# A change to a kernel

A Trainium2 kernel in Tile for eight cores. Each change is traced through the code before it is run; then its result is given, and at the end why.

## The inputs

From the reference program:

~~~python
D_MODEL = 1024
BATCH = 1
SEQ = 512
DEPTH = 2
N_A_LAYERS = DEPTH // 2
N_B_LAYERS = DEPTH - N_A_LAYERS
GDN_HEADS = 8
GDN_DK = 128
GDN_DV = 128
GDN_QK_WIDTH = GDN_HEADS * GDN_DK
GDN_V_WIDTH = GDN_HEADS * GDN_DV
GDN_CONV = 4
GDN_CHUNK = 64
GDN_IN_WIDTH = 2 * GDN_QK_WIDTH + 2 * GDN_V_WIDTH + 2 * GDN_HEADS
FOX_HEADS = 16
FOX_HD = 64
FOX_WIDTH = FOX_HEADS * FOX_HD
FOX_QBLOCK = 128
KV_WIDTH = 2 * FOX_WIDTH + FOX_HEADS
D_FF = int(math.ceil(8 * D_MODEL / 3 / 256) * 256)
RMS_EPS = 1e-6
kernel_name = "yoco_gdn_fox_hybrid"
_drawn_inputs = setup_float32
def setup_float32(seed: int = 0) -> dict:
    key = jax.random.key(0)
    ks = jax.random.split(key, 20)
    f32 = jnp.float32
    def w(k, shape, fan_in):
        return jax.random.normal(k, shape, f32) * (fan_in ** -0.5)
    def gain(k, shape):
        return 1.0 + 0.1 * jax.random.normal(k, shape, f32)
    x = jax.random.normal(ks[0], (BATCH, SEQ, D_MODEL), f32)
    a_init = jax.random.uniform(ks[9], (N_A_LAYERS, GDN_HEADS), f32, 1.0, 16.0)
    dt = jnp.exp(jax.random.uniform(ks[10], (N_A_LAYERS, GDN_HEADS), f32, math.log(1e-3), math.log(0.1)))
    return {
        "x": x,
        "pre_mix_norm": gain(ks[1], (DEPTH, D_MODEL)),
        "post_mix_norm": gain(ks[2], (DEPTH, D_MODEL)),
        "pre_ffn_norm": gain(ks[3], (DEPTH, D_MODEL)),
        "post_ffn_norm": gain(ks[4], (DEPTH, D_MODEL)),
        "w_ffn_in": w(ks[5], (DEPTH, D_MODEL, 2 * D_FF), D_MODEL),
        "w_ffn_out": w(ks[6], (DEPTH, D_FF, D_MODEL), D_FF),
        "gdn_w_in": w(ks[7], (N_A_LAYERS, D_MODEL, GDN_IN_WIDTH), D_MODEL),
        "gdn_conv": w(ks[8], (N_A_LAYERS, GDN_CONV, 2 * GDN_QK_WIDTH + GDN_V_WIDTH), GDN_CONV),
        "gdn_a_log": jnp.log(a_init),
        "gdn_dt_bias": dt + jnp.log(-jnp.expm1(-dt)),
        "gdn_out_norm": gain(ks[11], (N_A_LAYERS, GDN_DV)),
        "gdn_w_out": w(ks[12], (N_A_LAYERS, GDN_V_WIDTH, D_MODEL), GDN_V_WIDTH),
        "kv_norm": gain(ks[13], (D_MODEL,)),
        "w_kv": w(ks[14], (D_MODEL, KV_WIDTH), D_MODEL),
        "b_forget": 2.0 + 0.5 * jax.random.normal(ks[15], (FOX_HEADS,), f32),
        "fox_w_q": w(ks[16], (N_B_LAYERS, D_MODEL, FOX_WIDTH), D_MODEL),
        "fox_w_o": w(ks[17], (N_B_LAYERS, FOX_WIDTH, D_MODEL), FOX_WIDTH),
    }
def setup_float32(seed=0):
    import zlib
    import numpy as np
    out = dict(_drawn_inputs(seed))
    spreads = {}
    factors = {}
    for name, (base, spread) in spreads.items():
        noise = np.random.default_rng([zlib.crc32(name.encode()), seed]).standard_normal(out[name].shape)
        drawn = base * np.exp(spread * noise) if base else spread * noise
        out[name] = __import__('jax').numpy.asarray(drawn.astype(out[name].dtype))
    for name, factor in factors.items():
        out[name] = (out[name] * factor).astype(out[name].dtype)
    return out
def setup_inputs():
    return {k: jnp.asarray(v).astype(jnp.bfloat16) for k, v in setup_float32(0).items()}
~~~

## The kernel

This version passes the check below. Parts that the changes do not touch are left out, as marked.

~~~python
import math
import ml_dtypes
import numpy as np
import concourse.bass as bass
from concourse import mybir
CORES = [list(range(8))]
ALU = mybir.AluOpType
DepClass = mybir.DependencyClass
ACTF = mybir.ActivationFunctionType
AX = mybir.AxisListType.X
BF = mybir.dt.bfloat16
F32 = mybir.dt.float32
EPS = 1e-6
NEG = -1e30
LEVELS = [1, 2, 4, 8, 16, 32, 64]
FT = [(0, 128), (128, 128), (256, 96)]
def input_shard_spec():
    eight = ("core_a", "core_b", "hbm")
    return {
        "w_ffn_out": (None, eight, None),
        "gdn_a_log": (None, eight),
        "gdn_dt_bias": (None, eight),
        "b_forget": (eight,),
    }
def _constants():
    a = np.arange(128)[:, None]
    b = np.arange(128)[None, :]
    cols = [np.where(b > a, -NEG, 0.0), np.where(a > b, NEG, 0.0)]
    for s in LEVELS:
        n = np.arange(64)[None, :] // s
        cols.append(np.where((a // (2 * s) == n) & ((a // s) % 2 == 1), -1.0, 0.0))
    cols.append(np.where(a == 2 * np.arange(64)[None, :], -1.0, 0.0))
    cols.append((a <= b) * 1.0)
    return np.eye(128).astype(ml_dtypes.bfloat16), np.concatenate(cols, axis=1).astype(ml_dtypes.bfloat16)
def kernel(tc, ins, outs):
    nc = tc.nc
    out = outs[0]
    PE, V, S, G, Q = nc.tensor, nc.vector, nc.scalar, nc.gpsimd, nc.sync
# ... lines 39 to 41 left out
    NB = cb_np.shape[1]
    with tc.sbuf_pool(name="sb", bufs=1) as pool, tc.sbuf_pool(name="wk", bufs=2) as work, tc.sbuf_pool(name="one", bufs=1) as one, tc.psum_pool(name="pa", bufs=4) as pa, tc.psum_pool(name="pb", bufs=4) as pb:
        def sb(name, shape, dt=BF):
            return pool.tile(shape, dt, name=name)
        def wk(tag, shape, dt=BF):
            return work.tile(shape, dt, name=tag, tag=tag)
        turn = [0]
        def bank(which=None, bf=False):
            if which is None:
                which = turn[0]
                turn[0] ^= 1
            shape, dt = ([128, 1024], BF) if bf else ([128, 512], F32)
            return (pb.tile(shape, dt, name="psb", tag="psb") if which else pa.tile(shape, dt, name="psa", tag="psa"))
        def bankb(which=None):
            return bank(which, True)
        xs = wk("hg", [128, 4, 1024])
# ... lines 58 to 61 left out
        ident = identt[:]
# ... lines 63 to 67 left out
        def load_w(j):
            Q.dma_start(out=wqkvz[:, :, j * 128:(j + 1) * 128], in_=win[:, :, bass.ds(pid * 128 + j * 1024, 128)])
# ... lines 70 to 83 left out
        maskB = cb[:, 128:256]
# ... lines 85 to 97 left out
        wout = one.tile([128, 8, 1024], BF, name="wout", tag="wo")
# ... lines 99 to 120 left out
        def order(after, before, cls=DepClass.NoSync):
            tc.add_manual_dep(after.ins, before.ins.name, mybir.DependencyInfo(cls, mybir.DependencyReason.DATA), reason="order")
        acts, tables = [], []
        def act(*a, **kw):
            i = S.activation(*a, **kw)
            if tables:
                order(i, tables[-1])
            acts.append(i)
            return i
        def table(name):
            t = S.preload_act_table_set(name)
            for i in acts:
                order(t, i)
            if tables:
                order(t, tables[-1])
            acts.clear()
            tables.append(t)
        LNEXP, SILU = "natural_log_exp_and_others", "silu_and_others"
# ... lines 139 to 142 left out
        eps = epst[:, 0:1]
        onesb_t = sb("onesb", [128, 128])
        V.memset(onesb_t[:], 1.0)
        onesb = onesb_t[:]
# ... lines 147 to 152 left out
        def nbc(i):
            return normf[:, i * 8:i * 8 + 8].unsqueeze(2).to_broadcast([128, 8, 64])
        PRE_MIX, POST_MIX, PRE_FFN, POST_FFN, KVN = 0, 2, 4, 6, 8
        def v3(t):
            return t[:].rearrange("p (k t) -> p k t", k=8)
        def ch(i):
            return slice(i * 128, (i + 1) * 128)
        def all_gather(dst, src, pattern="R p k t -> S p k (R t)"):
            with tc.collective(replica_groups=CORES, shared_outs=[dst], sems=1) as cc:
                (s,) = cc.sems
                inc = cc.remote_dma_broadcast_einops(dst, src, remote_sem=s, repeat=pattern)
                cc.wait_inc(s, inc, acquire=[dst])
        def all_to_all(dst, src):
            with tc.collective(replica_groups=CORES, shared_outs=[dst], sems=1) as cc:
                (s,) = cc.sems
                inc = cc.remote_dma_broadcast_einops(dst, src, remote_sem=s, rearrange="R p S f -> S p R f")
                cc.wait_inc(s, inc, acquire=[dst])
        def tok3(ap):
            return ap.rearrange("p (r t) -> p r t", r=8)
        def half(t, s, which):
            return t.rearrange("p (n two s) -> p n two s", two=2, s=s)[:, :, which, :]
        def ns(ap, s):
            return ap.rearrange("p (n s) -> p n s", s=s)
        def bc128(c):
            return c.to_broadcast([128, 128])
        def colb(c):
            return c.unsqueeze(2).to_broadcast([128, 4, 128])
        zz = sb("zz", [128, 512])
# ... lines 181 to 185 left out
        def warm(n):
            for _ in range(n):
                w_ = bank(1)
                PE.matmul(w_[:], zz[:, 0:128], zz[:], start=True, stop=True)
        manual = tc.manual_schedule(engines={mybir.EngineType.PE, mybir.EngineType.Activation, mybir.EngineType.DVE})
        manual.__enter__()
        junk = [one.tile([128, 512], BF, name="junk%d" % i, tag="fs%d" % (3 + i)) for i in range(2)]
        hA = wk("hg", [128, 8, 512])
        ssx = sb("ssx", [128, 4, 4], F32)
        identft = sb("identf", [128, 128], F32)
        identf = identft[:]
        V.tensor_copy(identf, ident)
        T = [sb("T%d" % i, [128, 256]) for i in range(2)]
        X = [sb("X%d" % i, [128, 256]) for i in range(2)]
        for i in range(2):
            for t in (T, X):
                G.tensor_copy(t[i][:].rearrange("p (i c) -> p i c", i=2), ident.unsqueeze(1).to_broadcast([128, 2, 128]))
        def stats_a(b):
            act(junk[0][:], xs[:, b, 0:512], ACTF.Square, accum_out=ssx[:, 0, b:b + 1])
        def stats_v(b, i=1):
            c_ = slice(512 * i, 512 * i + 512)
            V.tensor_tensor_reduce(junk[1][:], xs[:, b, c_], xs[:, b, c_], 1.0, 0.0, ALU.mult, ALU.add, ssx[:, i, b:b + 1])
        def stats(b):
            stats_a(b)
            stats_v(b)
        def evac_v(hf, tps):
            for k in range(4):
                V.tensor_scalar(hA[:, k, hf * 256:hf * 256 + 256], tps[0][:, k * 256:k * 256 + 256], normf[:, k:k + 1], None, ALU.mult)
        def evac_a(hf, tps):
            for k in range(4, 8):
                act(hA[:, k, hf * 256:hf * 256 + 256], tps[1][:, (k - 4) * 256:(k - 3) * 256], ACTF.Copy, scale=normf[:, k:k + 1])
        warm(5)
        tps0 = [bankb(0) for _ in range(2)]
        tps1 = [bankb(0) for _ in range(2)]
        def xpose_b(b, tps):
            for k in range(8):
                c0 = (k % 4) * 256 + (b % 2) * 128
                PE.transpose(tps[k // 4][:, c0:c0 + 128], xs[:, b, ch(k)], ident)
        rr = ssx[:, 2, :]
        def rscale(hf):
            h_ = slice(2 * hf, 2 * hf + 2)
            V.tensor_tensor(rr[:, h_], ssx[:, 0, h_], ssx[:, 1, h_], ALU.add)
        def rexp(hf):
            h_ = slice(2 * hf, 2 * hf + 2)
            act(rr[:, h_], rr[:, h_], ACTF.Ln, bias=eps, scale=1.0 / 1024)
            act(rr[:, h_], rr[:, h_], ACTF.Exp, scale=-0.5)
        def rrow(hf):
            p_ = bank(1)
            for i in range(2):
                PE.matmul(p_[:, ch(i)], bc128(rr[:, 2 * hf + i:2 * hf + i + 1]), identf, start=True, stop=True)
            return p_
        rsb = sb("rsb", [128, 512], F32)
        hs = [slice(0, 256), slice(256, 512)]
        xpose_b(0, tps0)
        stats(0)
        nps = bankb(1)
        PE.transpose(nps[:, 0:16], rows[0:16, :], ident[0:16, 0:16])
        V.tensor_copy(normf[:, 0:16], nps[:, 0:16])
        xpose_b(1, tps0)
# ... lines 245 to 253 left out
        stats_v(2, 0)
        act(rsb[:, hs[0]], rs0[:, 0:256], ACTF.Copy)
        cps_ = bankb(1)
        PE.transpose(cps_[:, 0:13], rowc[0:13, :], ident[0:13, 0:13])
        ctf = sb("ctf", [128, 13], F32)
        act(ctf[:], cps_[:, 0:13], ACTF.Copy)
        evac_a(1, tps1)
        kps = [bank(0), bank(0)]
        def kproj(hf):
            for k in range(8):
                PE.matmul(kps[hf][:, 0:256], wqkvz[:, k, ch(1)], hA[:, k, hs[hf]], start=(k == 0), stop=(k == 7))
        ba = bank(1)
        def bamm(js):
            for j in js:
                for k in range(8):
                    PE.matmul(ba[:, 2 * j:2 * j + 2], hA[:, k, ch(j)], wba[:, k, :], start=(k == 0), stop=(k == 7))
        kproj(0)
        bamm((0, 1))
        onf = ctf[:, 12:13]
        cdiag = sb("cdiag", [128, 12, 128])
        for j in (4, 5, 6, 7, 8, 9, 10, 11):
            G.tensor_scalar(cdiag[:, j, :], ident, ctf[:, j:j + 1], None, ALU.mult)
        trif = sb("trif", [128, 128], F32)
        G.tensor_copy(trif[:], trib)
        tri = trif[:]
        for j in (0, 1, 2, 3):
            G.tensor_scalar(cdiag[:, j, :], ident, ctf[:, j:j + 1], None, ALU.mult)
        V.tensor_tensor(cpad[:, 1, 3:259], kps[0][:, 0:256], rsb[:, hs[0]], ALU.mult)
        stats_v(2, 1)
        stats(3)
# ... lines 284 to 288 left out
        V.tensor_copy(gsf[:, 0:2], gsc[:])
        act(gsf[:, 2:3], gsf[:, 0:1], ACTF.Exp)
        nega, dtb = gsf[:, 2:3], gsf[:, 1:2]
        bav = ba[:, 0:8].rearrange("p (j c) -> p c j", c=2)
# ... lines 293 to 295 left out
        spb, spa = sm[:, 2, :], sm[:, 3, :]
        g, lnb, beta, nG, eG, ekd, egl, be, Gc, Gb = [sm[:, i, :] for i in range(6, 16)]
        sg_ = {}
        def conv(j, which):
            p_ = bank(which)
            for i in range(4):
                PE.matmul(p_[:], cdiag[:, 4 * j + i, :], cpad[:, j, i:i + 512], start=(i == 0), stop=(i == 3))
            return p_
        def convh(hf):
            p_ = bank(0)
            for i in range(4):
                PE.matmul(p_[:, 0:256], cdiag[:, 4 + i, :], cpad[:, 1, i + 256 * hf:i + 256 * hf + 256], start=(i == 0), stop=(i == 3))
            return p_
        def sig1(src, n, w=512):
            sg_[n] = (wk("sg_e", [128, 512], F32)[:, 0:w], wk("sg_s", [128, 512])[:, 0:w])
            act(sg_[n][0], src, ACTF.Exp, scale=-1.0)
        def sig2(n):
            act(sg_[n][0], sg_[n][0], ACTF.Ln, bias=1.0)
        def sig3(n):
            act(sg_[n][1], sg_[n][0], ACTF.Exp, scale=-1.0)
            return sg_[n][1]
        ck = sb("cv1", [128, 512])
        kT = sb("kT", [128, 512])
        sqk = wk("sq", [128, 512])
        rnk = wk("rn", [128, 512])
        lnr = wk("lnr", [128, 512], F32)
        U = sb("U", [128, 512])
        decTb = sb("decTb", [128, 512])
        def kmul(hf, cv):
            V.tensor_tensor(ck[:, hs[hf]], cv[:, 0:256], sg_["k%d" % hf][1], ALU.mult)
            V.tensor_tensor(sqk[:, hs[hf]], ck[:, hs[hf]], ck[:, hs[hf]], ALU.mult)
        def knorm_pe(hf):
            p_ = bank(0)
            PE.matmul(p_[:, 0:256], onesb, sqk[:, hs[hf]], start=True, stop=True)
            return p_
        def knorm(hf, p_):
            act(lnr[:, hs[hf]], p_[:, 0:256], ACTF.Ln, bias=eps)
            act(rnk[:, hs[hf]], lnr[:, hs[hf]], ACTF.Exp, scale=-0.5)
        def kfin(hf):
            V.tensor_tensor(kT[:, hs[hf]], ck[:, hs[hf]], rnk[:, hs[hf]], ALU.mult)
        def kk_pe(hf):
            p_ = bank(0)
            for i in range(2):
                c_ = ch(2 * hf + i)
                PE.matmul(p_[:, ch(i)], kT[:, c_], kT[:, c_], start=True, stop=True)
            return p_
        def u_of(hf, p_):
            V.tensor_tensor(U[:, hs[hf]], p_[:, 0:256], decTb[:, hs[hf]], ALU.mult)
        def grow_pe(src, hf, which):
            p_ = bank(which)
            for i in range(2):
                PE.matmul(p_[:, ch(i)], bc128(src[:, 2 * hf + i:2 * hf + i + 1]), identf, start=True, stop=False)
                PE.matmul(p_[:, ch(i)], ident, maskB, start=False, stop=True)
            return p_
        def dec_of(dst, p_, hf):
            for i in range(2):
                act(dst[:, ch(2 * hf + i)], p_[:, ch(i)], ACTF.Exp, bias=nG[:, 2 * hf + i:2 * hf + i + 1])
        def proj(j, which):
            p_ = bank(which)
            def mms(ks):
                for k in ks:
                    PE.matmul(p_[:], wqkvz[:, k, ch(j)], hA[:, k, :], start=(k == 0), stop=(k == 7))
            return p_, mms
# ... lines 359 to 362 left out
        sig1(cv0[:, 0:256], "k0", 256)
        V.tensor_tensor(vv, bav, rr.unsqueeze(1).to_broadcast([128, 2, 4]), ALU.mult)
        V.tensor_scalar(vv[:, 0, :], vv[:, 0, :], -1.0, None, ALU.mult)
        V.tensor_scalar(vv[:, 1, :], vv[:, 1, :], dtb, None, ALU.add)
        act(sp2, vv, ACTF.Abs)
        act(rsb[:, hs[1]], rs1[:, 0:256], ACTF.Copy)
        act(sp2, sp2, ACTF.Exp, scale=-1.0)
        V.tensor_tensor(cpad[:, 1, 259:515], kps[1][:, 0:256], rsb[:, hs[1]], ALU.mult)
        sig2("k0")
        act(sp2, sp2, ACTF.Ln, bias=1.0)
        sig3("k0")
        V.scalar_tensor_tensor(sp2, vv, 0.0, sp2, ALU.max, ALU.add)
# ... lines 375 to 387 left out
        V.tensor_scalar(nG, gps[:, 0:4], -1.0, None, ALU.mult)
        V.tensor_copy(Gc, gps[:, 0:4])
        gb0 = grow_pe(Gb, 0, 1)
        knorm(0, kn0)
# ... lines 392 to 394 left out
        kmul(1, cv1)
        dec_of(decTb, gb0, 0)
        h = {}
        h["qp"] = proj(0, 1)
# ... lines 399 to 402 left out
        u_of(0, kk0)
        dec_of(decTb, gb1, 1)
        knorm(1, kn1)
        wps = {}
        def stepA_pe(li, j):
            s = LEVELS[li]
            wp = wps[j] = bank(0)
            for i in range(2):
                r_ = half(ident if s == 1 else T[j][:, ch(i)], s, 0)
                PE.matmul(ns(wp[:, i * 64:(i + 1) * 64], s), U[:, ch(2 * j + i)], r_, start=True, stop=True)
        def stepA_dve(li, j):
            s = LEVELS[li]
            wp = wps[j]
            if s == 1:
                w1 = w1s[j] = wk("w1", [128, 128])
                V.tensor_tensor(w1[:].rearrange("p (i c) -> p i c", i=2), wp[:, 0:128].rearrange("p (i c) -> p i c", i=2),
                                lmask[0].unsqueeze(1).to_broadcast([128, 2, 64]), ALU.mult)
                return
            V.tensor_tensor(half(Ws[j][li - 1][:], s, 0).rearrange("p (i n) s -> p i n s", i=2), wp[:, 0:128].rearrange("p (i n s) -> p i n s", i=2, s=s),
                            ns(lmask[li], s).unsqueeze(1).to_broadcast([128, 2, 64 // s, s]), ALU.mult)
        def stepX1(j):
            x1 = wk("x1", [128, 128])
            G.tensor_tensor(x1[:].rearrange("p (i c) -> p i c", i=2), half(U[:, 256 * j:256 * j + 256], 1, 1).rearrange("p (i n) o -> p i (n o)", i=2),
                            m1t.unsqueeze(1).to_broadcast([128, 2, 64]), ALU.mult)
            G.tensor_tensor(half(X[j][:], 1, 1), half(X[j][:], 1, 1), x1[:].unsqueeze(2), ALU.add)
        uts = {}
        def stepB(li, j):
            s = LEVELS[li]
            W, Xj = Ws[j][li - 1], X[j]
            if s != 64:
                uts[j] = bank(0)
                for i in range(2):
                    PE.matmul(ns(uts[j][:, i * 64:(i + 1) * 64], s), Xj[:, ch(i)], half(W[:, ch(i)], s, 0), start=True, stop=True)
            ux = bank(0)
            for i in range(2):
                PE.matmul(ns(ux[:, i * 64:(i + 1) * 64], s), W[:, ch(i)], half(Xj[:, ch(i)], s, 1), start=True, stop=False)
                PE.matmul(ns(ux[:, i * 64:(i + 1) * 64], s), ident, half(Xj[:, ch(i)], s, 1), start=False, stop=True)
            act(half(Xj[:], s, 1), ns(ux[:, 0:128], s), ACTF.Copy)
        def stepT(li, j):
            s = LEVELS[li]
            if s == 1:
                V.tensor_tensor(half(T[j][:], 1, 0), half(T[j][:], 1, 0), w1s[j][:].unsqueeze(2), ALU.add)
            elif s != 64:
                V.tensor_tensor(half(T[j][:], s, 0), half(T[j][:], s, 0), ns(uts[j][:, 0:128], s), ALU.add)
        w1s = {}
        rhs = sb("rhs", [128, 4, 256])
        kd = sb("kd", [128, 4, 128])
        decT = sb("decT", [128, 512])
        eGr = sb("eGr", [128, 512])
        zs = sb("zs", [128, 512])
        gz = sb("gz", [128, 512])
        cq = sb("cv0", [128, 512])
        vT = sb("cv2", [128, 512])
        qT = sb("qT", [128, 512])
        qd = sb("qd", [128, 512])
        aqk = sb("aqk", [128, 512])
        def f_smalls():
            act(eG, gps[:, 0:4], ACTF.Exp)
            act(egl, gps[:, 4:8], ACTF.Exp)
            act(beta, lnb, ACTF.Exp)
            act(ekd, ekd, ACTF.Exp)
            act(be, Gb, ACTF.Exp)
        def f_g3(i):
            def f():
                if i == 0:
                    h["g3"] = bank(1)
                PE.matmul(h["g3"][:, ch(i)], bc128(Gc[:, i:i + 1]), identf, start=True, stop=False)
                PE.matmul(h["g3"][:, ch(i)], ident, maskB, start=False, stop=True)
            return f
        def f_cq(a, b):
            def f():
                if a == 0:
                    h["cq"] = bank(1)
                for i in range(a, b):
                    PE.matmul(h["cq"][:], cdiag[:, i, :], cpad[:, 0, i:i + 512], start=(i == 0), stop=(i == 3))
            return f
        def f_cpv():
            V.tensor_tensor(cpad[:, 2, 3:515], vproj[:], rsb[:], ALU.mult)
        def part(fn, i):
            return lambda: fn(ch(i))
        def f_g2alloc():
            h["g2"] = bank(1)
        def f_grow2(a, b):
            def f():
                for i in range(a, b):
                    PE.matmul(h["g2"][:, ch(i)], bc128(Gc[:, i:i + 1]), identf, start=True, stop=True)
            return f
        def f_eGr():
            act(eGr[:], h["g2"][:], ACTF.Exp)
        def f_dec(hf):
            return lambda: dec_of(decT, h["g3"][:, hs[hf]], hf)
        def f_qmul(s_):
            V.tensor_tensor(cq[:, s_], h["cq"][:, s_], sg_["q"][1][:, s_], ALU.mult)
        def f_sqq():
            h["sqq"] = wk("sq", [128, 512])
            V.tensor_tensor(h["sqq"][:], cq[:], cq[:], ALU.mult)
        def f_qn():
            h["qn"] = bank(1)
            PE.matmul(h["qn"][:], onesb, h["sqq"][:], start=True, stop=True)
        def f_qln():
            h["lnq"] = wk("lnr", [128, 512], F32)
            act(h["lnq"][:], h["qn"][:], ACTF.Ln, bias=eps)
        def f_qex():
            h["rnq"] = wk("rn", [128, 512])
            act(h["rnq"][:], h["lnq"][:], ACTF.Exp, scale=-0.5, bias=epst[:, 1:2])
        def f_qT():
            V.tensor_tensor(qT[:], cq[:], h["rnq"][:], ALU.mult)
            G.tensor_tensor(qd[:], qT[:], eGr[:], ALU.mult)
        def f_qk():
            h["qk"] = bank(1)
            for i in range(4):
                PE.matmul(h["qk"][:, ch(i)], kT[:, ch(i)], qT[:, ch(i)], start=True, stop=True)
        def f_aqk():
            V.tensor_tensor(aqk[:], h["qk"][:], decT[:], ALU.mult)
        def f_ktp():
            h["ktp"] = bankb(1)
            for i in range(4):
                PE.transpose(h["ktp"][:, ch(i)], kT[:, ch(i)], ident)
        def k3():
            return h["ktp"][:, 0:512].rearrange("p (i d) -> p i d", i=4)
        k3t = sb("k3t", [128, 512])
        def f_k3():
            act(k3t[:], h["ktp"][:, 0:512], ACTF.Copy)
            kv = k3t[:].rearrange("p (i d) -> p i d", i=4)
            G.tensor_tensor(kd[:], kv, colb(ekd), ALU.mult)
            G.tensor_tensor(rhs[:, :, 0:128], kv, colb(be), ALU.mult)
        def f_cv(a, b):
            def f():
                if a == 0:
                    h["cv"] = bank(1)
                for i in range(a, b):
                    PE.matmul(h["cv"][:], cdiag[:, 8 + i, :], cpad[:, 2, i:i + 512], start=(i == 0), stop=(i == 3))
            return f
        def f_vmul(s_):
            V.tensor_tensor(vT[:, s_], h["cv"][:, s_], sg_["v"][1][:, s_], ALU.mult)
        def f_vtp():
            h["vtp"] = bankb(1)
            for i in range(4):
                PE.transpose(h["vtp"][:, ch(i)], vT[:, ch(i)], ident)
        def f_rhsv(a, b):
            def f():
                for i in range(a, b):
                    act(rhs[:, i, 128:256], h["vtp"][:, ch(i)], ACTF.Copy, scale=beta[:, i:i + 1])
            return f
        def f_z(a, b):
            def f():
                if a == 0:
                    h["z"] = proj(3, 1)
                h["z"][1](range(a, b))
            return f
        def f_zs():
            V.tensor_tensor(zs[:], h["z"][0][:], rsb[:], ALU.mult)
        def f_gz():
            G.tensor_tensor(gz[:], zs[:], sg_["z"][1], ALU.mult)
        def f_q(a, b):
            def f():
                h["qp"][1](range(a, b))
            return f
        def f_cpq(s_):
            V.tensor_tensor(cpad[:, 0, 3 + s_.start:3 + s_.stop], h["qp"][0][:, s_], rsb[:, s_], ALU.mult)
        dve_at = {
            (1, 2): [part(f_cpq, 0)],
            (1, 3): [part(f_cpq, 1)],
            (2, 0): [part(f_cpq, 2)],
            (2, 1): [part(f_cpq, 3)],
            (3, 2): [part(f_vmul, 0)],
            (3, 3): [part(f_vmul, 1)],
            (4, 0): [part(f_vmul, 2)],
            (4, 1): [part(f_vmul, 3)],
            (4, 3): [part(f_qmul, 0)],
            (5, 0): [part(f_qmul, 1)],
            (5, 1): [part(f_qmul, 2)],
            (5, 2): [part(f_qmul, 3)],
            (5, 3): [f_sqq],
            (6, 3): [f_zs, f_qT],
        }
        pe_at = {
            (1, 0): [f_q(6, 7)],
            (1, 1): [f_q(7, 8)],
            (1, 2): [f_cv(0, 1)],
            (1, 3): [f_cv(1, 2)],
            (2, 0): [f_cv(2, 3)],
            (2, 1): [f_cv(3, 4), f_g2alloc],
            (2, 2): [f_cq(0, 1)],
            (2, 3): [f_cq(1, 2)],
            (3, 0): [f_cq(2, 3)],
            (3, 1): [f_cq(3, 4)],
            (3, 2): [f_grow2(0, 2)],
            (3, 3): [f_grow2(2, 4)],
            (4, 0): [f_g3(0), f_g3(1)],
            (4, 1): [f_g3(2)],
            (4, 2): [f_vtp],
            (4, 3): [f_g3(3)],
            (5, 0): [f_z(0, 1)],
            (5, 1): [f_z(1, 2)],
            (5, 2): [f_z(2, 3)],
            (5, 3): [f_z(3, 4)],
            (6, 0): [f_qn, f_z(4, 5)],
            (6, 1): [f_z(5, 6)],
            (6, 2): [f_z(6, 8)],
        }
        act_at = {
            (1, 0): [f_k3],
            (2, 2): [lambda: sig1(h["cv"][:], "v")],
            (2, 3): [lambda: sig2("v")],
            (3, 0): [lambda: sig3("v")],
            (3, 2): [lambda: sig1(h["cq"][:], "q")],
            (3, 3): [lambda: sig2("q")],
            (4, 0): [lambda: sig3("q")],
            (4, 2): [f_eGr],
            (4, 3): [f_rhsv(0, 2)],
            (5, 0): [f_rhsv(2, 4)],
            (5, 1): [f_dec(0)],
            (5, 2): [f_dec(1)],
            (6, 1): [f_qln],
            (6, 2): [f_qex],
        }
        def run(tab, key):
            for f in tab.get(key, []):
                f()
        stepA_pe(0, 0)
        vmm(range(6, 8))
        f_smalls()
        stepA_dve(0, 0)
        stepT(0, 0)
        stepX1(0)
        kfin(1)
        f_q(0, 2)()
        kk1 = kk_pe(1)
        f_q(2, 3)()
        f_cpv()
        u_of(1, kk1)
        stepA_pe(1, 0)
        f_q(3, 4)()
        stepA_pe(0, 1)
        f_q(4, 6)()
        stepA_dve(0, 1)
        stepX1(1)
        f_ktp()
        for li in range(1, 7):
            run(act_at, (li, 0))
            stepA_dve(li, 0)
            stepB(li, 0)
            run(dve_at, (li, 0))
            run(pe_at, (li, 0))
            run(act_at, (li, 1))
            stepT(li - 1, 1)
            stepA_pe(li, 1)
            run(dve_at, (li, 1))
            run(pe_at, (li, 1))
            run(act_at, (li, 2))
            stepT(li, 0)
            if li < 6:
                stepA_pe(li + 1, 0)
            run(dve_at, (li, 2))
            run(pe_at, (li, 2))
            run(act_at, (li, 3))
            stepA_dve(li, 1)
            stepB(li, 1)
            run(dve_at, (li, 3))
            run(pe_at, (li, 3))
        wu = sb("wu", [128, 4, 256])
        MT = sb("MT", [128, 2, 128])
        qe = sb("qe", [128, 512])
        og = sb("og", [128, 512])
        St = [None] * 3
        def wu_of(j):
            for i in range(2):
                p_ = bank(0)
                PE.matmul(p_[:, 0:256], X[j][:, ch(i)], rhs[:, 2 * j + i, :], start=True, stop=True)
                if i == 0:
                    V.tensor_copy(wu[:, 2 * j + i, :], p_[:, 0:256])
                else:
                    act(wu[:, 2 * j + i, :], p_[:, 0:256], ACTF.Copy)
        def state(i):
            sp = bank(1)
            PE.matmul(sp[:, 0:128], kd[:, i, :], wu[:, i, 128:256], start=True, stop=(i == 0))
            if i > 0:
                PE.matmul(sp[:, 0:128], MT[:, i - 1, :], St[i - 1][:], start=False, stop=True)
            s_ = sb("St%d" % i, [128, 128])
            V.tensor_copy(s_[:], sp[:, 0:128])
            St[i] = s_
        def mt(j):
            c = 1 + j
            mp = bank(0)
            PE.matmul(mp[:, 0:128], wu[:, c, 0:128], kd[:, c, :], start=True, stop=True)
            V.scalar_tensor_tensor(MT[:, j, :], ident, egl[:, c:c + 1], mp[:, 0:128], ALU.mult, ALU.subtract)
        def qeff(lo, hi):
            qp = bank(0)
            for i in range(lo, hi):
                PE.matmul(qp[:, ch(i)], wu[:, i, 0:128], aqk[:, ch(i)], start=True, stop=True)
            V.tensor_tensor(qe[:, 128 * lo:128 * hi], qd[:, 128 * lo:128 * hi], qp[:, 128 * lo:128 * hi], ALU.subtract)
        def outs_a(j):
            op = bank(1)
            for i in range(2 * j, 2 * j + 2):
                o_ = slice((i - 2 * j) * 128, (i - 2 * j) * 128 + 128)
                PE.matmul(op[:, o_], wu[:, i, 128:256], aqk[:, ch(i)], start=True, stop=(i == 0))
                if i > 0:
                    PE.matmul(op[:, o_], St[i - 1][:], qe[:, ch(i)], start=False, stop=True)
            sqo = wk("sqo", [128, 256])
            act(sqo[:], op[:, 0:256], ACTF.Square)
            return op, sqo
        def outs_b(j, op, sqo):
            gs = slice(256 * j, 256 * j + 256)
            ssp = bank(1)
            PE.matmul(ssp[:, 0:256], onesb, sqo[:], start=True, stop=True)
            om = wk("om", [128, 256])
            V.scalar_tensor_tensor(om[:], op[:, 0:256], onf, gz[:, gs], ALU.mult, ALU.mult)
            lno = wk("lno", [128, 256], F32)
            act(lno[:], ssp[:, 0:256], ACTF.Ln, bias=eps, scale=1.0 / 128)
            act(lno[:], lno[:], ACTF.Exp, scale=-0.5)
            V.tensor_tensor(og[:, gs], om[:], lno[:], ALU.mult)
        wu_of(0)
        f_qk()
        wu_of(1)
        sig1(zs[:], "z")
        sig2("z")
        f_aqk()
        sig3("z")
        f_gz()
        state(0)
        mt(0)
        mt(1)
        state(1)
        qeff(1, 2)
        qeff(2, 4)
        state(2)
        oa = outs_a(0)
        ob = outs_a(1)
        outs_b(0, *oa)
        outs_b(1, *ob)
        warm(3)
        nps2 = bankb(1)
        PE.transpose(nps2[:, 0:72], rows[0:72, :], ident[0:72, 0:72])
        V.tensor_copy(normf[:, 16:72], nps2[:, 16:72])
        bff = sb("bff", [128, 2], F32)
        V.tensor_copy(bff[:], bfg[:])
        xtp = bankb(1)
        for k in range(8):
            PE.transpose(xtp[:, k * 64:(k + 1) * 64], xq[:, ch(k)], ident[0:64, 0:64])
        x0 = sb("x0", [128, 512], F32)
        V.tensor_copy(x0[:], xtp[:, 0:512])
        manual.__exit__(None, None, None)
        def warm_on(src, n):
            for _ in range(n):
                w_ = bank()
                PE.matmul(w_[:], zz[:, 0:128], src, start=True, stop=True)
        SEGS = [(0, 6), (6, 2)]
        def out_proj(o_, w_, name):
            oall = sb(name, [128, 8, 64])
            all_to_all(oall[:], v3(o_))
            warm_on(o_[:], 5)
            segs = []
            for c0, n in SEGS:
                p_ = bank()
                for c in range(c0, c0 + n):
                    for h in range(8):
                        PE.matmul(p_[:, (c - c0) * 64:(c - c0 + 1) * 64], w_[:, h, c * 128:(c + 1) * 128], oall[:, h, :], start=(h == 0), stop=(h == 7))
                segs.append((p_, c0, n))
            return segs
        def sumsq(segs, extra=None):
            ss = bank()
            for t, c0, n in segs:
                sq = wk("sq", [128, 512])
                act(sq[:, 0:n * 64], t[:, 0:n * 64], ACTF.Square)
                if extra:
                    extra(t, c0, n)
                for k in range(n):
                    PE.matmul(ss[:, 0:64], onesb, sq[:, k * 64:(k + 1) * 64], start=(c0 + k == 0), stop=(c0 + k == 7))
            return ss
        def scaled(dst, segs, w):
            for t, c0, n in segs:
                V.tensor_tensor(dst[:, c0 * 64:(c0 + n) * 64].rearrange("p (k t) -> p k t", k=n), t[:, 0:n * 64].rearrange("p (k t) -> p k t", k=n),
                                w[:, c0:c0 + n].unsqueeze(2).to_broadcast([128, n, 64]), ALU.mult)
        def rs_of(ss, out_, dt):
            ln = wk("ln64", [128, 65], F32)[:, 0:64]
            act(ln[:], ss[:, 0:64], ACTF.Ln, bias=eps, scale=1.0 / 1024)
            act(out_, ln[:], ACTF.Exp, scale=-0.5)
        def b64(t, n=8):
            return t.unsqueeze(1).to_broadcast([128, n, 64])
        def wbc(t):
            return t.unsqueeze(2).to_broadcast([128, 8, 64])
        def nw(i):
            return normf[:, i * 8:i * 8 + 8]
        class Next:
            pass
        def chain(xin, xw0, segs, wpost, wboth, name, early=False):
            n = Next()
            fw = wk("fwb", [128, 512])
            ss = sumsq(segs, lambda t, c0, m: scaled(fw, [(t, c0, m)], wboth))
            warm_on(zz[:], 6 if early else 4)
            rsbf = wk("rsbf", [128, 64])
            ln = wk("ln64", [128, 65], F32)[:, 0:64]
            act(ln[:], ss[:, 0:64], ACTF.Ln, bias=eps, scale=1.0 / 1024)
            act(rsbf[:], ln[:], ACTF.Exp, scale=-0.5)
            rs = wk("rs", [128, 64], F32)
            act(rs[:], ln[:], ACTF.Exp, scale=-0.5)
            n.hT = wk("hg", [128, 8, 512])
            R = 65 if early else 64
            rgt = one.tile([128, 520], F32, name="rg", tag="rg")
            n.rg = rgt[:, 0:8 * R].rearrange("p (r t) -> p r t", r=8)
            xw = wk("xwb", [128, 512])
            n.x = sb(name, [128, 512], F32)
            parts = [(0, 2), (2, 4), (4, 8)] if early else [(0, 2), (2, 8)]
            ctx = tc.collective(replica_groups=CORES, shared_outs=[n.hT[:, a:b, :] for a, b in parts] + [n.rg], sems=len(parts) + 1)
            cc = ctx.__enter__()
            incs = []
            for hf, (k0, k1) in enumerate(parts):
# ... lines 811 to 813 left out
                V.tensor_tensor(xw[:, c_], fw[:, c_], xw0[:, c_], ALU.add)
                incs.append(cc.remote_dma_broadcast_einops(n.hT[:, k0:k1, :], xw[:, c_].rearrange("p (k t) -> p k t", t=64), remote_sem=cc.sems[hf], repeat="R p k t -> S p k (R t)"))
            def send_r(r_):
                incs.append(cc.remote_dma_broadcast_einops(n.rg, r_, remote_sem=cc.sems[len(parts)], repeat="R p t -> S p R t"))
            if early:
                ss2 = bank()
                sq2 = wk("sq", [128, 512])
                for k0, k1 in parts:
                    c_ = slice(k0 * 64, k1 * 64)
                    act(sq2[:, c_], xw[:, c_], ACTF.Square)
                    for k in range(k0, k1):
                        PE.matmul(ss2[:, 0:64], onesb, sq2[:, k * 64:(k + 1) * 64], start=(k == 0), stop=(k == 7))
                for k in range(8):
                    for d in range(2):
                        PE.matmul(ss2[64 * d:64 * d + 64, 64:65], sq2[:, k * 64:(k + 1) * 64], onesb[:, 0:1], start=(k == 0), stop=(k == 7))
                r_ = wk("rown", [128, 65], F32)
                ln2 = wk("ln64", [128, 65], F32)
                act(ln2[:], ss2[:, 0:65], ACTF.Ln, bias=eps, scale=1.0 / 1024)
                act(r_[:], ln2[:], ACTF.Exp, scale=-0.5)
                send_r(r_[:])
            warm_on(xw[:], 5 if early else 4)
            for hf, (k0, k1) in enumerate(parts):
                cc.wait_inc(cc.sems[hf], incs[hf], acquire=[n.hT[:, k0:k1, :]])
            fwp = one.tile([128, 512], F32, name="fw", tag="fw")
# ... lines 838 to 840 left out
            def finish():
                if not early:
                    ss2 = sumsq([(n.x, 0, 8)])
                    r_ = wk("rown", [128, 65], F32)[:, 0:64]
                    rs_of(ss2, r_, F32)
                    send_r(r_)
                cc.wait_inc(cc.sems[len(parts)], incs[len(parts)], acquire=[n.rg])
                ctx.__exit__(None, None, None)
            n.finish = finish
            if early:
                finish()
            n.rb = n.rg[:, :, 0:64] if early else n.rg.rearrange("p r t -> p (r t)")
            return n
        def ffn(l, nx, extra=None, gap=None):
            hT, rb = nx.hT, nx.rb
            ac = one.tile([128, 3, 512], BF, name="act", tag="act")
            ps = [[bank(0), bank(1)] for _ in FT]
            def mms(m, gu, ks):
                f0, fn = FT[m]
                off = 352 * gu
                for k in ks:
                    i = PE.matmul(ps[m][gu][0:fn, :], wgu[l][:, k, off + f0:off + f0 + fn], hT[:, k, :], start=(k == 0), stop=(k == 7))
                return i
# ... lines 864 to 872 left out
            def omm(c, ms):
                if c not in outs_:
                    outs_[c] = bank()
                for m in ms:
                    fn = FT[m][1]
                    PE.matmul(outs_[c][:], w2[l][0:fn, m, c * 128:(c + 1) * 128], ac[0:fn, m, :], start=(m == 0), stop=(m == 2))
            def tail(m):
                fn = FT[m][1]
                gs = wk("gs", [128, 512])
                V.tensor_tensor(gs[0:fn], ps[m][0][0:fn, :], rb[0:fn, :], ALU.mult)
                sg = wk("sg", [128, 512])
                act(sg[0:fn], gs[0:fn], ACTF.Silu)
                su = wk("su", [128, 512])
                V.tensor_tensor(su[0:fn], ps[m][1][0:fn, :], rb[0:fn, :], ALU.mult)
                V.tensor_tensor(ac[0:fn, m, :], sg[0:fn], su[0:fn], ALU.mult)
            for m in range(3):
                first = mms(m, 0, range(2, 8)) if m == 0 else mms(m, 0, range(2, 8)) and first
                mms(m, 1, range(2, 8))
                tail(m)
# ... lines 892 to 896 left out
            PIECES = [(0, 2), (2, 2), (4, 2), (6, 1), (7, 1)]
            fs = [one.tile([128, 8, 64 * n], BF, name="fs%d" % pc, tag="fs%d" % pc) for pc, (_, n) in enumerate(PIECES)]
            fr = [one.tile([128, 8, 64 * n], BF, name="fr%d" % pc, tag="fr%d" % pc) for pc, (_, n) in enumerate(PIECES)]
            with tc.collective(replica_groups=CORES, shared_outs=[t[:] for t in fr], sems=5) as cc:
                incs = []
                for pc, (c0, n) in enumerate(PIECES):
                    for c in range(c0, c0 + n):
# ... lines 904 to 906 left out
                        if c % 2 == 0:
                            V.tensor_copy(dst, tok3(outs_[c][:]))
                        else:
                            act(dst, tok3(outs_[c][:]), ACTF.Copy)
                    incs.append(cc.remote_dma_broadcast_einops(fr[pc][:], fs[pc][:], remote_sem=cc.sems[pc], rearrange="R p S f -> S p R f"))
                segs = [(bank(), c0, n) for c0, n in SEGS]
                for pc, (c0, n) in enumerate(PIECES):
# ... lines 914 to 916 left out
                    elif pc == 2:
                        warm_on(fs[1][:, 0:4, :].rearrange("p a b -> p (a b)"), 1)
                    t, s0, _ = segs[0 if c0 < 6 else 1]
                    for r in range(8):
                        PE.matmul(t[:, (c0 - s0) * 64:(c0 - s0 + n) * 64], ident, fr[pc][:, r, :], start=(r == 0), stop=(r == 7))
            return segs, first
        manual = tc.manual_schedule(engines={mybir.EngineType.PE, mybir.EngineType.Activation, mybir.EngineType.DVE})
# ... lines 924 to 928 left out
        V.tensor_tensor(v3(xw0), v3(x0), wbc(nw(PRE_FFN)), ALU.mult)
        mixA = out_proj(og, wout, "oallA")
        n1 = chain(x0, xw0, mixA, nw(POST_MIX), wpn[:, 0, :], "x1")
        xw1 = wk("xw0", [128, 512])
        def fox_weights():
            V.tensor_copy(xw1[:], n1.x[:])
            for k in range(8):
                V.tensor_scalar(wk_[:, k, :], wk_[:, k, :], normf[:, 64 + k:65 + k], None, ALU.mult)
                V.tensor_scalar(wv_[:, k, :], wv_[:, k, :], normf[:, 64 + k:65 + k], None, ALU.mult)
                V.tensor_scalar(wf_[:, k, :], wf_[:, k, :], normf[:, 64 + k:65 + k], None, ALU.mult)
                V.tensor_scalar(wq_[:, k, :], wq_[:, k, :], normf[:, 8 + k:9 + k], None, ALU.mult)
        fA, first = ffn(0, n1, fox_weights)
        wo = one.tile([128, 8, 1024], BF, name="wo", tag="wo")
# ... lines 942 to 950 left out
        def kq(p_, w_, ks):
            for k in ks:
                PE.matmul(p_[:], w_[:, k, :], hB[:, k, :], start=(k == 0), stop=(k == 7))
# ... lines 954 to 966 left out
        for h in range(2):
            V.tensor_copy(rc[hs0[h], :], n2.rg.rearrange("p (j two) t -> p j two t", two=2)[hs0[h], :, h, 64])
        V.tensor_tensor(fv, fps[:, 0:8].rearrange("p (j h) -> p j h", h=2), rc[:].unsqueeze(2).to_broadcast([128, 4, 2]), ALU.mult)
        V.tensor_tensor(fv, fv, bff[:].unsqueeze(1).to_broadcast([128, 4, 2]), ALU.add)
        act(fl[:, 1, :], fl[:, 0, :], ACTF.Abs)
        act(fl[:, 1, :], fl[:, 1, :], ACTF.Exp, scale=-1.0)
        act(fl[:, 1, :], fl[:, 1, :], ACTF.Ln, bias=1.0)
        V.scalar_tensor_tensor(fl[:, 2, :], fl[:, 0, :], 0.0, fl[:, 1, :], ALU.min, ALU.subtract)
        kq(qp2, wq_, (4, 5))
# ... lines 976 to 980 left out
        cps = bank(0)
        PE.matmul(cps[:, 0:8], tri, fl[:, 2, :], start=True, stop=False)
        PE.matmul(cps[:, 2:8], onesf, pre[:, 2:8], start=False, stop=True)
        kq(qp2, wq_, (6, 7))
        vps = [bank(1), bank(0)]
        def vmm_(js):
            for j in js:
                for k in range(8):
                    PE.matmul(vps[j // 2][:, ch(j % 2)], hB[:, k, ch(j)], wv_[:, k, :], start=(k == 0), stop=(k == 7))
# ... lines 990 to 998 left out
        for h in range(2):
            a0 = 64 - 64 * h
            for j in range(4):
                PE.matmul(augp[h][a0:a0 + 3, ch(j)], spl[:, 2 * j + h, :], ident, start=True, stop=True)
        V.tensor_tensor(tok3(ka[1][hs0[1], :]), tok3(kp[hs0[1], :]), rB[hs0[1]], ALU.mult)
        for h in range(2):
# ... lines 1005 to 1015 left out
        def at_scores(u):
            h, i = seq[u]
            n = 128 * (i + 1)
            sp = sps[u] = bank(0)
            PE.matmul(sp[:, 0:n], qa[h][:, ch(i)], ka[h][:, 0:n], start=True, stop=False)
            PE.matmul(sp[:, ch(i)], ident, maskA, start=False, stop=True)
        def at_max(u):
            n = 128 * (seq[u][1] + 1)
            V.tensor_reduce(mx[:, u:u + 1], sps[u][:, 0:n], AX, ALU.min)
        def at_exp(u):
            n = 128 * (seq[u][1] + 1)
            pn = wk("pn", [128, 512])
            act(pn[:, 0:n], sps[u][:, 0:n], ACTF.Exp, scale=-1.0, bias=mx[:, u:u + 1])
            pts[u] = pn
        def at_tp(u):
            i = seq[u][1]
            tps[u] = bankb(1)
            for j in range(i + 1):
                PE.transpose(tps[u][:, ch(j)], pts[u][:, ch(j)], ident)
        def at_copy(u):
            n = 128 * (seq[u][1] + 1)
            pt = wk("pt", [128, 512])
            if u % 2 == 0:
                V.tensor_copy(pt[:, 0:n], tps[u][:, 0:n])
            else:
                act(pt[:, 0:n], tps[u][:, 0:n], ACTF.Copy)
            pts[u] = pt
        def at_pv(u):
            h, i = seq[u]
            if h == 0:
                pvs[i] = bank(1)[:, 0:130].rearrange("p (h c) -> p h c", h=2)
            for j in range(i + 1):
                PE.matmul(pvs[i][:, h, :], pts[u][:, ch(j)], va[:, j, h, :], start=(j == 0), stop=(j == i))
        def at_norm(i):
            ons[i] = wk("on", [128, 128])
            rec = sums[:, 2 * i:2 * i + 2]
            V.reciprocal(rec, pvs[i][:, :, 64])
            V.tensor_tensor(ons[i][:].rearrange("p (h c) -> p h c", h=2), pvs[i][:, :, 0:64], rec.unsqueeze(2).to_broadcast([128, 2, 64]), ALU.mult)
        def at_back(i):
            otps[i] = bankb(1)
            PE.transpose(otps[i][:, 0:128], ons[i][:], ident)
        def at_of(i):
            act(of[:, ch(i)], otps[i][:, 0:128], ACTF.Copy)
        def va_(js):
            for j in js:
                act(va[:, j, :, 0:64], vps[j // 2][:, ch(j % 2)].rearrange("p (h c) -> p h c", h=2), ACTF.Copy, scale=rc[:, j:j + 1])
# ... lines 1062 to 1096 left out
        def backT(dst, src, ks):
            for k in ks:
                a, kk = k // 4, k % 4
                PE.transpose(dst[64 * a:64 * a + 64, ch(kk)], src[:, k * 64:(k + 1) * 64], ident)
        def keep_x3():
            xb = wk("fwb", [128, 512])
            V.tensor_copy(xb[:], n3.x[:])
            xt = bankb(1)
            backT(xt, xb, range(8))
            act(x3T[:], xt[:, 0:512], ACTF.Copy)
# ... lines 1107 to 1137 left out
~~~

## The check

Each version is built for the chip and then run in the instruction-level simulator with its race detector on. The run must end, and the outputs must be finite and agree with the reference within bounds. A version can fail by a data race, a semaphore race, a deadlock, NaN or inf, wrong values, a read of memory that it has not written, or a refusal by the build. The simulator fills memory that was never written with NaN and refuses most reads of bytes that still belong to an earlier tile. Tile gives a tile its slot at its first write; tiles of one tag take their slots in the order in which the code first writes them, while other ready work may be reordered; a deadlock over slots is found when the kernel is built. The race detector takes semaphore waits and drains, with what follows from them, as order. Queue order serves between TensorE's matmuls and transposes, except in the row-tile case below; on another engine it does not order a compute instruction's write after an earlier compute instruction's read, whatever the distance. It also counts as data races, when nothing orders them, two engines on one PSUM bank and 32-partition quadrant, reads included; two matmuls from different row tiles of one tiling mode into one bank and quadrant; and two Pool instructions in which different Q7 cores both read or both write the same 16 partitions, the cores being counted from each operand's start partition. A wait on an engine's compute instruction covers its earlier compute instructions. Most reads of SBUF or PSUM bytes last written under another tensor's name are refused, padding included.

## Change 1, to the kernel above

~~~diff
--- before.py
+++ after.py
@@ -462,13 +462,8 @@
             act(beta, lnb, ACTF.Exp)
             act(ekd, ekd, ACTF.Exp)
             act(be, Gb, ACTF.Exp)
-        def f_g3(i):
-            def f():
-                if i == 0:
-                    h["g3"] = bank(1)
-                PE.matmul(h["g3"][:, ch(i)], bc128(Gc[:, i:i + 1]), identf, start=True, stop=False)
-                PE.matmul(h["g3"][:, ch(i)], ident, maskB, start=False, stop=True)
-            return f
+        def f_mask():
+            PE.matmul(h["g2"][:].rearrange("p (i c) -> p i c", i=4), ident, maskB.unsqueeze(1).to_broadcast([128, 4, 128]), start=False, stop=True, skip_group_check=True)
         def f_cq(a, b):
             def f():
                 if a == 0:
@@ -485,12 +480,12 @@
         def f_grow2(a, b):
             def f():
                 for i in range(a, b):
-                    PE.matmul(h["g2"][:, ch(i)], bc128(Gc[:, i:i + 1]), identf, start=True, stop=True)
+                    PE.matmul(h["g2"][:, ch(i)], bc128(Gc[:, i:i + 1]), identf, start=(i == 0), stop=True, skip_group_check=True)
             return f
         def f_eGr():
             act(eGr[:], h["g2"][:], ACTF.Exp)
         def f_dec(hf):
-            return lambda: dec_of(decT, h["g3"][:, hs[hf]], hf)
+            return lambda: dec_of(decT, h["g2"][:, hs[hf]], hf)
         def f_qmul(s_):
             V.tensor_tensor(cq[:, s_], h["cq"][:, s_], sg_["q"][1][:, s_], ALU.mult)
         def f_sqq():
@@ -536,7 +531,6 @@
         def f_vmul(s_):
             V.tensor_tensor(vT[:, s_], h["cv"][:, s_], sg_["v"][1][:, s_], ALU.mult)
         def f_vtp():
-            h["vtp"] = bankb(1)
             for i in range(4):
                 PE.transpose(h["vtp"][:, ch(i)], vT[:, ch(i)], ident)
         def f_rhsv(a, b):
@@ -547,6 +541,7 @@
         def f_z(a, b):
             def f():
                 if a == 0:
+                    h["vtp"] = bankb(1)
                     h["z"] = proj(3, 1)
                 h["z"][1](range(a, b))
             return f
@@ -565,16 +560,15 @@
             (1, 3): [part(f_cpq, 1)],
             (2, 0): [part(f_cpq, 2)],
             (2, 1): [part(f_cpq, 3)],
-            (3, 2): [part(f_vmul, 0)],
-            (3, 3): [part(f_vmul, 1)],
-            (4, 0): [part(f_vmul, 2)],
-            (4, 1): [part(f_vmul, 3)],
+            (3, 3): [part(f_vmul, 0)],
+            (4, 0): [part(f_vmul, 1)],
+            (4, 1): [part(f_vmul, 2)],
+            (4, 2): [part(f_vmul, 3)],
             (4, 3): [part(f_qmul, 0)],
             (5, 0): [part(f_qmul, 1)],
             (5, 1): [part(f_qmul, 2)],
             (5, 2): [part(f_qmul, 3)],
             (5, 3): [f_sqq],
-            (6, 3): [f_zs, f_qT],
         }
         pe_at = {
             (1, 0): [f_q(6, 7)],
@@ -587,19 +581,17 @@
             (2, 3): [f_cq(1, 2)],
             (3, 0): [f_cq(2, 3)],
             (3, 1): [f_cq(3, 4)],
-            (3, 2): [f_grow2(0, 2)],
-            (3, 3): [f_grow2(2, 4)],
-            (4, 0): [f_g3(0), f_g3(1)],
-            (4, 1): [f_g3(2)],
-            (4, 2): [f_vtp],
-            (4, 3): [f_g3(3)],
-            (5, 0): [f_z(0, 1)],
-            (5, 1): [f_z(1, 2)],
-            (5, 2): [f_z(2, 3)],
-            (5, 3): [f_z(3, 4)],
-            (6, 0): [f_qn, f_z(4, 5)],
-            (6, 1): [f_z(5, 6)],
-            (6, 2): [f_z(6, 8)],
+            (3, 2): [f_grow2(0, 1)],
+            (3, 3): [f_grow2(1, 2)],
+            (4, 0): [f_grow2(2, 3)],
+            (4, 1): [f_grow2(3, 4)],
+            (4, 3): [f_z(0, 1), f_vtp],
+            (5, 0): [f_mask, f_z(1, 2)],
+            (5, 1): [f_z(2, 3)],
+            (5, 2): [f_z(3, 4)],
+            (5, 3): [f_z(4, 5)],
+            (6, 0): [f_z(5, 6), f_qn],
+            (6, 1): [f_z(6, 8)],
         }
         act_at = {
             (1, 0): [f_k3],
@@ -610,10 +602,10 @@
             (3, 3): [lambda: sig2("q")],
             (4, 0): [lambda: sig3("q")],
             (4, 2): [f_eGr],
-            (4, 3): [f_rhsv(0, 2)],
-            (5, 0): [f_rhsv(2, 4)],
+            (5, 0): [f_rhsv(0, 2)],
             (5, 1): [f_dec(0)],
             (5, 2): [f_dec(1)],
+            (5, 3): [f_rhsv(2, 4)],
             (6, 1): [f_qln],
             (6, 2): [f_qex],
         }
@@ -658,7 +650,8 @@
             run(pe_at, (li, 2))
             run(act_at, (li, 3))
             stepA_dve(li, 1)
-            stepB(li, 1)
+            if li < 6:
+                stepB(li, 1)
             run(dve_at, (li, 3))
             run(pe_at, (li, 3))
         wu = sb("wu", [128, 4, 256])
@@ -699,38 +692,49 @@
                 PE.matmul(op[:, o_], wu[:, i, 128:256], aqk[:, ch(i)], start=True, stop=(i == 0))
                 if i > 0:
                     PE.matmul(op[:, o_], St[i - 1][:], qe[:, ch(i)], start=False, stop=True)
-            sqo = wk("sqo", [128, 256])
-            act(sqo[:], op[:, 0:256], ACTF.Square)
-            return op, sqo
-        def outs_b(j, op, sqo):
+            act(sqo[:, 256 * j:256 * j + 256], op[:, 0:256], ACTF.Square)
+            PE.matmul(ssp[:, 256 * j:256 * j + 256], onesb, sqo[:, 256 * j:256 * j + 256], start=True, stop=True)
+            return op
+        def outs_m(j, op):
             gs = slice(256 * j, 256 * j + 256)
-            ssp = bank(1)
-            PE.matmul(ssp[:, 0:256], onesb, sqo[:], start=True, stop=True)
-            om = wk("om", [128, 256])
-            V.scalar_tensor_tensor(om[:], op[:, 0:256], onf, gz[:, gs], ALU.mult, ALU.mult)
-            lno = wk("lno", [128, 256], F32)
-            act(lno[:], ssp[:, 0:256], ACTF.Ln, bias=eps, scale=1.0 / 128)
-            act(lno[:], lno[:], ACTF.Exp, scale=-0.5)
-            V.tensor_tensor(og[:, gs], om[:], lno[:], ALU.mult)
+            V.scalar_tensor_tensor(om[:, gs], op[:, 0:256], onf, gz[:, gs], ALU.mult, ALU.mult)
+        wb = []
+        def warmz():
+            if len(wb) % 3 == 0:
+                wb.append(bank(0))
+            else:
+                wb.append(wb[-1])
+            PE.matmul(wb[-1][:], zz[:, 0:128], zz[:], start=True, stop=True)
         wu_of(0)
+        stepB(6, 1)
+        state(0)
+        mt(0)
+        f_zs()
+        f_qT()
+        wu_of(1)
         f_qk()
-        wu_of(1)
+        state(1)
+        mt(1)
+        f_aqk()
         sig1(zs[:], "z")
+        qeff(1, 2)
+        state(2)
+        qeff(2, 4)
         sig2("z")
-        f_aqk()
         sig3("z")
         f_gz()
-        state(0)
-        mt(0)
-        mt(1)
-        state(1)
-        qeff(1, 2)
-        qeff(2, 4)
-        state(2)
+        sqo = wk("sq", [128, 512])
+        om = wk("rn", [128, 512])
+        lno = wk("lnr", [128, 512], F32)
+        rno = wk("rn", [128, 512])
+        ssp = bank(0)
         oa = outs_a(0)
         ob = outs_a(1)
-        outs_b(0, *oa)
-        outs_b(1, *ob)
+        outs_m(0, oa)
+        outs_m(1, ob)
+        act(lno[:], ssp[:], ACTF.Ln, bias=eps, scale=1.0 / 128)
+        act(rno[:], lno[:], ACTF.Exp, scale=-0.5)
+        V.tensor_tensor(og[:], om[:], rno[:], ALU.mult)
         warm(3)
         nps2 = bankb(1)
         PE.transpose(nps2[:, 0:72], rows[0:72, :], ident[0:72, 0:72])
~~~

### Trace

1. Hunks in order.
- `f_g3` removed; `f_mask` adds `maskB` to all four blocks of `h["g2"]` in one `start=False` matmul.
- `f_grow2` uses `start=(i == 0)`; `f_dec` reads `h["g2"]`.
- The `vtp` tile() call moves from `f_vtp` into `f_z(0,1)`.
- Tables: `f_vmul` shifts one place later, `f_grow2` is spread over four places, `f_vtp` goes to (4,3), `f_rhsv` to (5,0) and (5,3), `f_z` starts at (4,3), and `f_zs`, `f_qT` leave the tables.
- `stepB(6, 1)` leaves the loop.
- The tail is reordered. `outs_b` is replaced by shared `sqo` (tag sq), `om` and `rno` (tag rn), `lno` (tag lnr) and `ssp` (one psa bank). `warmz` is defined.

2. Accumulation in g2. Do the four blocks survive one start flag? i=0 at (3,2) has start set. The Trainium skill's PSUM page says this clears the written-bits of the whole 2 KiB bank over the quadrants written, which here are all four, and then writes columns 0–127. i=1 at (3,3) has no start, finds the bits of columns 128–255 clear, overwrites and sets them. i=2 (256–383) and i=3 (384–511) do the same. No other matmul touches that bank while the tile lives. When `f_mask` runs, all 512 columns have the bit set on all quadrants, so it adds. With the old flag, start on every block, each later block would have cleared the bits of the earlier ones; the new flag avoids exactly that.

3. The mask against the unmasked read. `f_eGr` needs rows without the mask. It is at ACT (4,2); the last row block is at PE (4,1), traced before it, so the read depends on all four writes. `f_mask` is at PE (5,0), traced after, and writes bytes that ACT has read, so Tile makes it wait. `f_dec(0)` at ACT (5,1) and `f_dec(1)` at (5,2) are traced after PE (5,0), so they depend on the mask. `dec_of` slices `p_[:, ch(i)]` for i = 0, 1 from a 256-wide view, as it did with g3. The masked value is G plus about -1e30, whose exp is 0, as before.

4. Operands of `f_mask`. Stationary `ident` is [128,128] bf16. Moving is `maskB.unsqueeze(1).to_broadcast([128, 4, 128])`, 512 columns with a step of 0 in the middle dim. The output view is [128,4,128], contiguous, one bank. 512 columns is the stated maximum. Dim 0 carries the partitions in both. Zero steps already feed the PE through `bc128`, there as a stationary operand; the Trainium skill does not say that a moving operand may not repeat. `skip_group_check` stands beside groups marked stop and then added to; whether the builder has that argument is not visible in the printed lines.

5. The psb slots (4). Writes from the loop on: ktp (before li=1), cv at (1,2), cq at (2,2), g2 at (3,2), z at (4,3), vtp at (4,3), qn at (6,0).
- Releases: ktp after ACT (1,0), qp after DVE (2,1), cv after DVE (4,2) `part(f_vmul, 3)`, cq after DVE (5,2), g2 after ACT (5,2), vtp after ACT (5,3).
- First trip, cv at (1,2): qp and vproj may be live; ktp's reader was traced at (1,0).
- Middle, g2 at (3,2): cv, cq, g2 are live, three.
- At (4,3): cq, g2, z, vtp are live, four exactly; cv's last reader is traced at (4,2). No later reader is needed.
- At (6,0): z and qn are live; the rest have readers traced earlier.
Is the early `bankb(1)` for vtp a trap, since z is written before vtp? The slot comes at first write, so z takes its slot first and vtp after; both fit.

6. vtp data. `f_vtp` at (4,3) transposes all four blocks of `vT`. Their writers are DVE (3,3), (4,0), (4,1), (4,2), all traced before. `sig3("v")` at ACT (3,0) precedes the first multiply. `f_rhsv(0, 2)` at ACT (5,0) is traced after PE (4,3), so `h["vtp"]` exists. `rhs` blocks 2–3 are written at ACT (5,3); their reader is `wu_of(1)`, after the loop. The sg_s slots rotate k0, k1, v, q, z: q needs k1's, read by `kmul(1, cv1)` before the loop; z needs v's, read last at (4,2).

7. z and q. `f_z` covers k 0–1, 1–2, 2–3, 3–4, 4–5, 5–6, 6–8: all eight once, start at 0 and stop at 7. `f_qn` at PE (6,0) reads `sqq`, written at DVE (5,3); `f_qln` is at (6,1), `f_qex` at (6,2). `f_zs` and `f_qT` now follow `mt(0)`, still before `sig1(zs[:], "z")`, `f_qk` and `qeff`.

8. Does anything read X[1] before `stepB(6, 1)`? `wu_of(0)` uses X[0], finished by `stepB(6, 0)` in the loop. `stepB(6, 1)` uses `Ws[1][5]`, written by `stepA_dve(6, 1)`, which stays in the loop, and the T/X of level 5; for s=64 it makes no `uts`. `wu_of(1)` follows it.

9. Tail order. `state(0)` reads kd 0, wu 0. `mt(0)` reads wu 1, present from `wu_of(0)`. `state(1)` reads MT 0, St 0, wu 1. `mt(1)` reads wu 2, after `wu_of(1)`. `f_aqk` comes after `f_qk`; `qeff(1, 2)` after `f_aqk`; `state(2)` reads MT 1, St 1, wu 2; `qeff(2, 4)` reads wu 2, 3. `outs_a(0)` reads St 0 and qe block 1; `outs_a(1)` reads St 1, St 2, qe blocks 2, 3. Each has a writer traced before it.

10. Shared output tiles. Does the second start on `ssp` spoil the first half? `ssp[:, 256:512]` with start clears bits, and the data of columns 0–255 stay; that group is already complete. The Ln reads all 512 columns after both. sq: sqk, sqq, sqo, two slots; sqo needs sqk's, whose readers are the `knorm_pe` matmuls. rn: rnk, rnq, om, rno; om needs rnk's (last read `kfin(1)`), rno needs rnq's (`f_qT`), and om and rno then fill both slots, with no further one needed. lnr: lno takes the first one's slot. All are [128,512] of the same dtype per tag. The closures `sqo`, `ssp`, `om` are bound before the first `outs_a` call.

11. Banks between engines. op0 is read by ACT (square) and DVE (`outs_m`): one bank, two engines, which Tile's same-bank tracking orders. `scalar_tensor_tensor` takes one PSUM input, `op`, and SBUF `gz`, so the one-PSUM-input limit holds. psa in the tail: each tile is read directly after its writes, so at most ssp and one or two others are live. `rno` is bf16 in place of an fp32 `lno`, a rounding of about 0.4 percent before a bf16 result, in line with `rnk`. `warmz` is never called.

12. Forecast. No fault found. The riskiest new access is `f_mask` adding into g2 between two ACT reads; it is closed by `start=(i == 0)`, which leaves all bits set, and by the trace order (4,2) `f_eGr`, (5,0) `f_mask`, (5,1) `f_dec(0)`. What remains open is the builder's view of the group flags. The version should pass.

Verdict before the run: it passes the check (chance of passing: 89 in 100).

### Result

The version passed the check.

## Why change 1 passed

A near version produced NaN or inf:

~~~text
concourse.bass_interp.WorkerFailure: Worker process crashed during simulation: 3 (exit code 1), 5 (exit code 1), 6 (exit code 1)
Worker 3 raised bass_rust.NonfiniteError: dt.float32@psb_818_set:[[512, 128], [1, 256]]_acted has 1454 nonfinite elements, 4.437255859375%
(The other workers' errors are in this exception's `raised`, and on stderr.)
~~~

From that version to this one:

~~~diff
--- before.py
+++ after.py
@@ -481,5 +481,5 @@
             def f():
                 for i in range(a, b):
-                    PE.matmul(h["g2"][:, ch(i)], bc128(Gc[:, i:i + 1]), identf, start=True, stop=True)
+                    PE.matmul(h["g2"][:, ch(i)], bc128(Gc[:, i:i + 1]), identf, start=(i == 0), stop=True, skip_group_check=True)
             return f
         def f_eGr():
~~~

The likeliest break is `f_mask`, one `start=False` matmul over all four blocks of `h["g2"]`. It adds only where PSUM's written-bits are set. The Trainium skill's PSUM page gives the rule: a first matmul clears the bits of the whole 2 KiB bank over the quadrants it writes, not the data, and a matmul without the flag overwrites where the bit is clear. `start=(i == 0)` clears once. Blocks 1 to 3 overwrite clear columns and set their bits, so all 512 columns are set when the mask adds.

The near version differs only in that line: it has `start=True` and no `skip_group_check`. Block 3's matmul then leaves bits only in columns 384 to 511. `f_eGr` still reads good rows, since the data survive, but `f_mask` replaces blocks 0 to 2 with 0 or -1e30. `dec_of` adds bias `nG`, so kept entries become exp(-G) without the row term, and with a strongly decaying G they become huge.

The message reports 1454 nonfinite of 32768 elements of a psb read 256 columns wide. That is likely the `ACTF.Square` on `op[:, 0:256]`, which sits downstream of `aqk`. The message does not name the matmul. The message lists workers 3, 5 and 6 as crashed, and only worker 3's error is printed.

The trace in hindsight. Step 2 decided it: it states that starting every block "would have cleared the bits of the earlier ones", which is exactly the near version's fault. Step 3 supplied the order around the mask, `f_eGr` at (4,2), `f_mask` at (5,0), `f_dec(0)` at (5,1).

No step that the result turns on is false. Step 8 has a slip: it lists T among what `stepB(6, 1)` uses, but `stepB` reads only `Ws`, `X` and `ident`; T enters through `stepA_pe(6, 1)`, which stays in the loop, so the step's conclusion holds.

The pass settles the doubts left in step 4, that the builder takes `skip_group_check` and a moving operand with a zero step, and the check's tolerance of the bf16 `rno` in step 11. It settles them for the build and the simulator; no chip run is shown. Step 5's live set before (1,2) leaned partly on left-out lines for `vproj`, and the pass shows the slots suffice.

To carry over. When several column blocks of one PSUM bank are to be added to later by a single matmul without the start flag, check that only the first matmul issued into that bank and those quadrants carries the flag, since each further start clears the bits of the blocks before it while their data still read correctly.
